# A change to a kernel

A Trainium2 kernel in raw Bass. Each change is traced through the code before it is run; then its result is given, and at the end why.

## The inputs

From the reference program:

~~~python
D_MODEL = 1024
BATCH = 1
SEQ = 1024
DEPTH = 1
DEC_BATCH = 1
DEC_SEQ = 32
PAST_LEN = 1024
CHUNK = 64
D_MIX = D_MODEL
D_RET = D_MIX // 2
H_RET = 4
DK_RET = D_RET // H_RET
DV_RET = DK_RET
D_CONV = D_MIX - D_RET
CONV_W = 3
D_IN = 4 * D_RET + 3 * D_CONV
ROPE_THETA = 10000.0
RMS_EPS = 1e-6
PEER_HEADS = 8
N_KEYS = 128
N_EXPERTS = N_KEYS * N_KEYS
PEER_TOPK = 16
D_KEY = 256
D_KEY_HALF = D_KEY // 2
PEER_BLOCK = 256
kernel_name = "hybrid_retention_shortconv_peer_stream_step"
_drawn_inputs = setup_inputs
def setup_inputs(seed: int = 0) -> dict:
    key = jax.random.key(seed)
    ks = jax.random.split(key, 16)
    nrm = jax.random.normal
    f32 = jnp.float32
    return {
        "x_prompt": nrm(ks[0], (BATCH, SEQ, D_MODEL), f32),
        "x_sample": nrm(ks[1], (DEC_BATCH, DEC_SEQ, D_MODEL), f32),
        "state_ret": nrm(ks[2], (DEPTH, DEC_BATCH, H_RET, DK_RET, DV_RET), f32),
        "state_conv": nrm(ks[3], (DEPTH, DEC_BATCH, CONV_W - 1, D_CONV), f32),
        "norm_mix_g": 1.0 + 0.02 * nrm(ks[4], (DEPTH, D_MODEL), f32),
        "w_in": nrm(ks[5], (DEPTH, D_MODEL, D_IN), f32) * D_MODEL ** -0.5,
        "conv_w": nrm(ks[6], (DEPTH, CONV_W, D_CONV), f32) * CONV_W ** -0.5,
        "w_out": nrm(ks[7], (DEPTH, D_MIX, D_MODEL), f32) * D_MIX ** -0.5,
        "norm_ffn_g": 1.0 + 0.02 * nrm(ks[8], (DEPTH, D_MODEL), f32),
        "peer_wq": nrm(ks[9], (DEPTH, D_MODEL, PEER_HEADS * D_KEY), f32) * D_MODEL ** -0.5,
        "peer_keys1": nrm(ks[10], (DEPTH, PEER_HEADS, N_KEYS, D_KEY_HALF), f32) * D_KEY_HALF ** -0.5,
        "peer_keys2": nrm(ks[11], (DEPTH, PEER_HEADS, N_KEYS, D_KEY_HALF), f32) * D_KEY_HALF ** -0.5,
        "peer_u": nrm(ks[12], (DEPTH, N_EXPERTS, D_MODEL), f32) * D_MODEL ** -0.5,
        "peer_v": nrm(ks[13], (DEPTH, N_EXPERTS, D_MODEL), f32) * PEER_HEADS ** -0.5,
        "norm_final_g": 1.0 + 0.02 * nrm(ks[14], (D_MODEL,), f32),
    }
def setup_inputs(seed=0):
    import zlib
    import numpy as np
    out = dict(_drawn_inputs(seed))
    spreads = {}
    factors = {'norm_ffn_g': 2.89, 'norm_final_g': 2.874}
    for name, (base, spread) in spreads.items():
        noise = np.random.default_rng([zlib.crc32(name.encode()), seed]).standard_normal(out[name].shape)
        drawn = base * np.exp(spread * noise) if base else spread * noise
        out[name] = __import__('jax').numpy.asarray(drawn.astype(out[name].dtype))
    for name, factor in factors.items():
        out[name] = (out[name] * factor).astype(out[name].dtype)
    return out
~~~

## The kernel

This version passes the check below. Parts that the changes do not touch are left out, as marked.

~~~python
from contextlib import ExitStack
import concourse.bass as bass
from concourse import mybir
F32 = mybir.dt.float32
I32 = mybir.dt.int32
U32 = mybir.dt.uint32
ALU = mybir.AluOpType
ACT = mybir.ActivationFunctionType
AX_X = mybir.AxisListType.X
P = 128
D = 1024
KC = D // P
SEQ = 1024
DEC = 32
TOK = SEQ + DEC
TILES = SEQ // P
SAMPLE = TILES
H = 4
RET = H * P
CH = (D - RET) // P
PH = 8
BLK = 2 * PH
NK = 128
TOPK = 16
STEPS = PH * TOPK
QUADS = P // DEC
TOTAL = TILES * STEPS + STEPS // QUADS
RING = 7
BUFFERS = 3
UNIT = 256
RET_UNITS = 4 * RET // UNIT
CONV_UNITS = 3 * CH
EPS = 1e-6
LOWEST = -3.0e38
GROUPS = [(0, 1), (2, 3, 4), (5, 6, 7, SAMPLE)]
# ... lines 36 to 38 left out
RET_EVERY = [4, 3, 3]
# ... lines 40 to 47 left out
LATER_AT = {4: (369, 11), 6: (654, 16), 7: (775, 10), SAMPLE: (856, 9)}
# ... lines 49 to 52 left out
QUADS_IN = 0
def rows_of(t):
    return P if t < SAMPLE else DEC
def group_of(t):
    return [j for j, tiles in enumerate(GROUPS) if t in tiles][0]
def width(j):
    return sum(rows_of(t) for t in GROUPS[j])
def column(t):
    return P * (t - GROUPS[group_of(t)][0])
def place(t):
    return GROUPS[group_of(t)].index(t)
def first_use_at(j):
    return FIRST_USE[j]
# ... lines 66 to 69 left out
def out_at(t):
    j = group_of(t)
    after = mix_at(SAMPLE) + 22 + 10 * place(t) if j == 2 else mix_at(t) + 22
    return max(after, conv_at(j) + CONV_EVERY[j] * CONV_UNITS + 2 + 10 * place(t))
# ... lines 74 to 89 left out
def outs_before_back(t):
    return sum(out_at(u) <= end_of(t) for u in range(TILES + 1))
# ... lines 92 to 98 stand in the diff
def x_turn(t):
    return [x[1:] for x in TURNS].index((t, "x"))
# ... lines 101 to 127 left out
        first, every = LATER_AT[t]
# ... lines 129 to 140 left out
def copied(n):
    return copies_before(PASSES[n][3] + 1)
def scores_before(slot):
    return sum(keys_at(h, t) < slot for h, t in SCORES)
def turns_before(slot):
    return sum(x[0] < slot for x in TURNS)
# ... lines 147 to 166 left out
def use_at(j, kind, unit, t=None):
    return [x[:3] for x in USES[j]].index((kind, unit, t))
# ... lines 169 to 172 left out
def taken_after(j, q):
    kind, _, t, slot = USES[j][q]
    if j == 0 and t == 1:
# ... lines 176 to 182 stand in the diff
def taken(j, q):
    flat = [x[0] for u in USES[:j] for x in u] + [x[0] for x in USES[j][:q + 1]]
    by_act = flat[-1] in ("ret", "C")
    return "act" if by_act else "dve", sum((k in ("ret", "C")) == by_act for k in flat)
# ... lines 187 to 214 left out
def layer_kernel(nc, xT, x, w_ret, w_conv, w_out, wq, keysT, uv, g_mix, g_ffn, g_fin, conv_par,
                 ret_state, cos_sin, decay_p, decay_s, edge_p, edge_s, block_decay, ident, sel, iota,
                 y, out_ret_p, out_ret_s, out_conv_p, out_conv_s):
    with ExitStack() as ctx:
        def sb(name, shape, dt=F32):
            return ctx.enter_context(nc.sbuf_tensor(name, shape, dt))
        def sem(name):
            return ctx.enter_context(nc.semaphore(name))
        wide = max(width(j) for j in range(len(GROUPS)))
        ring = sb("ring", [P, RING, 2 * D])
# ... lines 225 to 229 left out
        conv_out = sb("conv_out", [P, CH, wide])
        conv_tmp = sb("conv_tmp", [P, 2, wide + 4])
        turn = sb("turn", [P, 2 * D])
# ... lines 233 to 235 left out
        pairs_left = sb("pairs_left", [P, 2, 2 * NK])
        top_v = sb("top_v", [P, 2, TOPK])
        top_i = sb("top_i", [P, 2, TOPK], U32)
# ... lines 239 to 243 left out
        pick_f = sb("pick_f", [P, TOPK])
        idx = sb("idx", [P, 5, STEPS], I32)
# ... lines 246 to 248 left out
        xn = sb("xn", [P, 2, D])
# ... lines 250 to 253 left out
        ident_sb = sb("ident_sb", [P, P])
# ... lines 255 to 262 left out
        eps_sb = sb("eps_sb", [P, 1])
# ... lines 264 to 270 stand in the diff
        ret_o = rot[:, 0:H, :]
# ... lines 272 to 274 left out
        pairs = pairs_left[:, 0, :].rearrange("p (i j) -> p i j", i=TOPK)
# ... lines 276 to 281 stand in the diff
        def xnT_of_group(j):
            at = xn_in if j else turn
            return at[:, 0:KC * width(j)].rearrange("p (k c) -> p k c", k=KC)
        def qk_of(t):
            return qkvg[:, t % 3, 0:2 * RET] if t < SAMPLE else x1[:, 2, :]
# ... lines 287 to 294 left out
        def gatedT_of(t):
            return vg_of(t)[:, RET:].rearrange("p (h c) -> p h c", h=H) if t < SAMPLE else gatedT_s[:, :, :]
        def x1_of(t):
            return x1[:, t % 3, :] if t < SAMPLE else vg_of(5)
        def turned_of(t):
            return xn[:, t, :] if t < 2 else qk_of(t) if t < SAMPLE else vg_of(6)
        def scores_of(t, h):
            if t not in LATER:
                return scores[:, :, :]
            if t == 6:
                return qk_of(5 + h // 4)[:, h % 4 * 2 * NK:(h % 4 + 1) * 2 * NK].rearrange("p (s k) -> p s k", s=2)
            at = qkvg[:, 1, :] if t == SAMPLE else turn
# ... lines 307 to 312 stand in the diff
            return qk_of(t)
        def x_of(t):
            return x1_of(t) if residual_stays(t) else qk_of(t)
        def residual_in(eng, t):
            eng.wait_ge(x_in[t], 16)
# ... lines 318 to 320 left out
        x1_ps = ctx.enter_context(nc.psum_tensor("x1_ps", [P, D], F32))
        tp = ctx.enter_context(nc.psum_tensor("tp", [P, 2, 512], F32))
        mm = ctx.enter_context(nc.psum_tensor("mm", [P, 2, 512], F32))
# ... lines 324 to 330 left out
        def query_bank(n, s):
            w = pass_width(n)
# ... lines 333 to 338 stand in the diff
                return qT[:, s * 2 * P:s * 2 * P + w]
            return conv_tmp[:, 0, 0:w] if s else qT[:, 0:w]
        def xnT_of_first():
            return qk_of(0).rearrange("p (k c) -> p k c", k=KC)
        def xnT_of_pass(n):
            j, h, tiles = PASSES[n][:3]
            if tiles == (0,):
                return xnT_of_first()
            at = column(tiles[0])
            return xnT_of_group(j)[:, :, at:at + pass_width(n)]
        consts_in, w_out_in, keys_in, par_in, g_mix_in = (sem("consts_in"), sem("w_out_in"), sem("keys_in"),
                                                          sem("par_in"), sem("g_mix_in"))
# ... lines 351 to 357 stand in the diff
        x_ahead_in = {t: sem(f"x_ahead_in{t}") for t in range(4, TILES + 1)}
        last_ret_in, early_in = sem("last_ret_in"), sem("early_in")
        ret_in = [sem(f"ret_in{u}") for u in range(RING)]
        stream_in = [sem(f"stream_in{b}") for b in range(BUFFERS)]
        x_in = [sem(f"x_in{t}") for t in range(TILES + 1)]
# ... lines 363 to 366 left out
        x_squared, x_rooted, x_scaled = sem("x_squared"), sem("x_rooted"), sem("x_scaled")
        projected, act_took, dve_took = sem("projected"), sem("act_took"), sem("dve_took")
# ... lines 369 to 375 left out
        wout_done, x1_ready, x1_squared, xn_ready = (sem("wout_done"), sem("x1_ready"), sem("x1_squared"),
                                                     sem("xn_ready"))
        xnT_ready, xnT_copied = sem("xnT_ready"), sem("xnT_copied")
        queried, query_copied, keyed, keyed_copied = (sem("queried"), sem("query_copied"), sem("keyed"),
                                                      sem("keyed_copied"))
# ... lines 381 to 403 left out
        def started(*generators):
            return [[g, FIRST - 1] for g in generators]
        def bc(ap, axis, n):
            ap = ap.unsqueeze(axis)
            shape = list(ap.shape)
            shape[axis] = n
            return ap.broadcast_to(shape)
# ... lines 411 to 421 left out
        def _(sp):
# ... lines 423 to 433 stand in the diff
                        sp.dma_start(par[:, :, :], conv_par).then_inc(par_in, 16)
                for i in range(2):
                    sp.dma_start(last_ret[i], w_ret[RING][:, i * D:(i + 1) * D]).then_inc(last_ret_in, 16)
# ... lines 437 to 454 left out
            def used(i):
                kind, j, n = STREAM[i][2:]
# ... lines 457 to 463 stand in the diff
                    t, i = n
                    q = use_at(0, "ChB"[(2 * i + 1) % 3], 2 * i + 1, 1 if i >= CONV_UNITS // 4 else t)
# ... lines 466 to 515 left out
            def load_x(t):
                n = rows_of(t)
                rows = slice(t * P, t * P + n)
                if residual_stays(t):
# ... lines 520 to 526 stand in the diff
                    wait(sp, xn_placed, t - 4)
# ... lines 528 to 530 left out
                sp.dma_start(x1_of(t)[0:n, :], x[rows, :]).then_inc(x_in[t], 16)
# ... lines 532 to 564 left out
        def _(pool):
            for g in range(TOTAL):
                t, k = tile_of(g)
                if t == SAMPLE:
# ... lines 569 to 574 stand in the diff
                if g >= RING:
                    pool.wait_ge(slot_free, g - RING + 1)
                else:
                    pool.wait_ge(projected, use_at(0, "ret", g, 1) + 1)
                rows = idx[:, QUADS_IN if t == SAMPLE else t % 5, k:k + 1]
                pool.indirect_dma_start(ring[:, g % RING, :], None, uv,
# ... lines 581 to 588 stand in the diff
                n, r = rows_of(t), t
# ... lines 590 to 592 left out
                wait(act, x1_ready, (0, 1, GROUPS[2][0])[group_of(t)])
# ... lines 594 to 603 left out
            def projection(j):
                for q, (kind, unit, t, slot) in enumerate(USES[j]):
# ... lines 606 to 610 left out
                    if kind == "C":
# ... lines 612 to 617 left out
                        act.activation(gate_c[:, 0:w], bank[:, 0:w], ACT.Copy).then_inc(act_took, 1)
                        continue
                    n, at = rows_of(t), (unit % 4) * UNIT
                    if unit in (0, 4):
                        wait(act, x1_ready, GROUPS[j][0])
                        if t == SAMPLE and unit:
# ... lines 624 to 629 stand in the diff
                at = mix_at(t)
                yield at
                act.wait_ge(act_took, taken(j, use_at(j, "ret", RET_UNITS - 1, t))[1])
# ... lines 633 to 637 left out
                for i in range(2):
                    act.wait_ge(qkT_ready, 2 * r + i + 1)
                    act.activation(qkT[:, i * H:(i + 1) * H, 0:n],
                                   tp[:, i, :].rearrange("p (h c) -> p h c", h=H)[:, :, 0:n],
                                   ACT.Copy).then_inc(qkT_copied, 1)
                yield at + 16
# ... lines 644 to 650 stand in the diff
            def out(t):
                n, r, j = rows_of(t), t, group_of(t)
                at = out_at(t)
                yield at + 10
# ... lines 655 to 661 stand in the diff
                    act.activation(stat[:, 7:8], stat[:, 6:7], ACT.Identity, bias=eps_sb[:, :],
                                   scale=1.0 / D).then_inc(first_squared, 1)
                    yield FIRST_ROOT
                    act.wait_ge(x1_ready, 1)
                    act.wait_ge(first_squared, 2)
# ... lines 667 to 678 left out
                act.activation(stat[0:n, root:root + 1], stat[0:n, root:root + 1], ACT.Sqrt, bias=eps_sb[0:n, :],
                               scale=1.0 / D).then_inc(x1_squared, 1)
            def turn_round(c):
                slot, t, of = TURNS[c]
# ... lines 683 to 698 stand in the diff
                    act.wait_ge(silu_done, sum(mix_at(t) < copy_at(m) for t in range(TILES + 1)))
                    w = pass_width(m)
                    if m == 0:
                        for s in range(2):
                            act.wait_ge(queried, s + 1)
                            act.activation(queryT(m, s), query_bank(m, s), ACT.Copy).then_inc(query_copied, 1)
                        continue
                    act.wait_ge(queried, 2 * (m + 1))
                    act.wait_ge(first_keyed, 2)
                    wait(act, keyed, score(h, tiles[0]) - 1)
                    if w <= 2 * P:
                        act.activation(qT[:, :].rearrange("p (s c) -> p s c", s=2)[:, :, 0:w],
                                       mm[:, PASSES[m][5], :].rearrange("p (s c) -> p s c", s=2)[:, :, 0:w],
                                       ACT.Copy).then_inc(query_copied, 1)
                    else:
                        for s in range(2):
                            act.activation(queryT(m, s), query_bank(m, s), ACT.Copy).then_inc(query_copied, 1)
            def score_copies():
                for c, (h, t) in enumerate(SCORES):
                    if c == 0:
                        continue
                    n = rows_of(t)
                    yield scores_at(h, t)
                    act.wait_ge(keyed, c)
                    if t not in LATER:
                        wait(act, scores_read, prompt(h, t))
                    scored = tp[0:n, c % 2, 0:2 * NK].rearrange("p (s k) -> p s k", s=2)
                    if PASSES[pass_of(h, t)][2] == (0,):
                        act.wait_ge(first_rooted, 1)
                        act.activation(scores_of(t, h), scored, ACT.Copy, scale=stat[:, 5:6]).then_inc(keyed_copied, 1)
                        continue
                    act.activation(scores_of(t, h)[0:n, :, :], scored, ACT.Copy).then_inc(keyed_copied, 1)
            def exponentials():
                for t, first, last in GATES:
                    n = rows_of(t)
                    yield choose_at(last, t) + 6
                    act.wait_ge(exp_in, pick(last, t) + 1)
                    g = gate[0:n, t % 5, first * TOPK:(last + 1) * TOPK]
                    if (t, last) == (0, 0):
                        act.wait_ge(first_rooted, 1)
                        act.activation(g, g, ACT.Exp, scale=stat[:, 5:6]).then_inc(exp_done, 1)
                        continue
                    act.activation(g, g, ACT.Exp).then_inc(exp_done, 1)
            def quads():
                yield QUADS_AT
                y_stored(act, 6)
                act.wait_ge(xn_ready, SAMPLE + 1)
                for q in range(QUADS):
                    act.activation(xn[q * DEC:(q + 1) * DEC, SAMPLE % 2, :], turned_of(SAMPLE)[0:DEC, :],
                                   ACT.Copy).then_inc(quads_xn, 1)
            def finish(t):
# ... lines 750 to 767 left out
                act.activation(xn[0:n, t % 2, :], x1_ps[0:n, :], ACT.Square,
                               accum_out=stat[0:n, 6:7]).then_inc(sum_squared, 1)
                yield sum_root_at(t)
                act.wait_ge(sum_squared, 2 * t + 1)
                act.activation(stat[0:n, 6:7], stat[0:n, 6:7], ACT.Sqrt, bias=eps_sb[0:n, :],
                               scale=1.0 / D).then_inc(sum_squared, 1)
            programs = started(*[finish(t) for t in range(TILES + 1)],
# ... lines 775 to 781 stand in the diff
                act.wait_ge(dotted, g + 1)
                d = dots[:, g % RING:g % RING + 1]
# ... lines 784 to 792 left out
                act.activation(w, d, ACT.Copy,
                               scale=gate[:, QUADS_IN if t == SAMPLE else t % 5, k:k + 1]).then_inc(weighed, 1)
                act.wait_ge(weighed, g + 1)
                v = ring[:, g % RING, D:2 * D]
                act.activation(v, v, ACT.Copy, scale=w).then_inc(scaled, 1)
                advance(programs, g)
            for slot in range(TOTAL, LAST + 1):
                advance(programs, slot)
        @block.tensor
# ... lines 802 to 808 stand in the diff
                    return None
                if kind == "wq" and j < 2:
                    pe.wait_ge(early_in, 16 * (j + 1))
                    return turn[:, :]
                if kind == "wq" and j == 2:
                    pe.wait_ge(early_in, 64)
# ... lines 815 to 818 left out
            def projection(j):
                xnj = xn_of_group(j)
                w = width(j)
                for q, (kind, unit, t, slot) in enumerate(USES[j]):
# ... lines 823 to 834 left out
                    if kind == "ret":
                        if t == GROUPS[j][0] or j == 0:
                            weight = item_in("ret", j, unit, t)
                            if weight is None:
                                weight = [last_ret[k // 4][:, k % 4 * UNIT:(k % 4 + 1) * UNIT] for k in range(KC)]
                            else:
                                weight = [weight[:, k * UNIT:(k + 1) * UNIT] for k in range(KC)]
                        n, at = rows_of(t), column(t)
                        for k in range(KC):
# ... lines 844 to 849 stand in the diff
                        if j == 0:
                            pe.wait_ge(xnT_copied, 2 * x_turn(t) + 2)
# ... lines 852 to 857 stand in the diff
                            if unit % 2 == 0:
                                item = item_in("conv", j, unit // 2)
                            columns = slice(0, w)
# ... lines 861 to 868 stand in the diff
                at = mix_at(t)
# ... lines 870 to 890 left out
                for h in range(H):
                    yield at + 9 + h
                    v = vg_of(t)[0:n, h * P:(h + 1) * P]
                    pe.matmul(mm[0:n, 0, h * P:(h + 1) * P], decayed_of(t)[0:n, h, 0:n], v, start=True, stop=True)
# ... lines 895 to 901 stand in the diff
                ins.then_inc(gatedT_ready, 1)
            def w_out_of(j, k):
                if k < KEPT:
                    return w_out_sb[:, k, :]
                if j == 0:
                    return parked[k - KEPT]
                return item_in("wout", j, (k - KEPT) // 2)[:, k % 2 * D:(k % 2 + 1) * D]
            def out(t):
                n, r, j = rows_of(t), t, group_of(t)
                at = out_at(t)
                for k in range(KC):
                    yield at + k
                    if k == 0:
                        pe.wait_ge(gatedT_copied, r + 1)
                        pe.wait_ge(dve_took, taken_all(j)[1])
                        wait(pe, x1_ready, r)
                        wait(pe, y_ready, sums_before_out(t))
                    lhsT = gatedT_of(t)[:, k, 0:n] if k < H else conv_out[:, k - H, column(t):column(t) + n]
                    for i in range(2):
                        ins = pe.matmul(x1_ps[0:n, i * 512:(i + 1) * 512], lhsT,
# ... lines 922 to 941 stand in the diff
                if of == "xn":
                    pe.wait_ge(xn_ready, t + 1)
                wait(pe, xnT_copied, 2 * c)
                scores_left_tp(scores_before(slot))
                retained = [t0 for t0 in range(TILES + 1) if mix_at(t0) + 15 <= slot]
                if retained:
# ... lines 948 to 969 stand in the diff
                        pe.wait_ge(dve_took, by_dve)
                    if pass_width(m) > 2 * P:
                        by_act, by_dve = taken_all(j)
                        pe.wait_ge(act_took, by_act)
                        pe.wait_ge(dve_took, by_dve)
# ... lines 975 to 991 stand in the diff
                            ins = pe.matmul(query_bank(m, s), weight[s][:, k, :], xnT_of_pass(m)[:, k, :],
                                            start=(k == 0), stop=(k == KC - 1))
                        ins.then_inc(queried, 1)
# ... lines 995 to 998 left out
            def scoring():
                for c, (h, t) in enumerate(SCORES):
# ... lines 1001 to 1006 stand in the diff
                            pe.matmul(tp[:, s, 0:NK], queryT(m, s), keys_sb[:, s, :],
                                      start=True, stop=True).then_inc(first_keyed, 1)
                        continue
                    pe.wait_ge(query_copied, copied(m))
                    pe.wait_ge(xnT_copied, 2 * turns_before(keys_at(h, t)))
# ... lines 1012 to 1018 left out
                    ins.then_inc(keyed, 1)
# ... lines 1020 to 1026 stand in the diff
            def back(t):
                n = rows_of(t)
                yield end_of(t) + 1
                if t < SAMPLE:
                    pe.wait_ge(sum_copied, t + 1)
                pe.wait_ge(x1_ready, outs_before_back(t))
                wait(pe, y_ready, t)
                total_T = sum_T[t] if t < SAMPLE else folded_T
                for c in range(KC):
                    if t == SAMPLE and c % 4 == 0:
# ... lines 1037 to 1043 stand in the diff
                               *[turn_round(c) for c in range(len(TURNS))], queries(), scoring())
            for slot in range(FIRST, 0):
# ... lines 1046 to 1071 left out
        def _(dve):
            done = [0]
            def op(ins):
                ins.then_inc(dve_op, 1)
                done[0] += 1
            def settle():
                dve.wait_ge(dve_op, done[0])
            dve.memset(eps_sb[:, :], EPS).then_inc(eps_set, 1)
            dve.memset(state_p[:, :, :], 0.0).then_inc(state_set, 1)
            op(dve.memset(new_tail[:, :, 0, :], 0.0))
# ... lines 1082 to 1087 stand in the diff
                for i in range(2):
                    cols = slice(i * D // 2, (i + 1) * D // 2)
                    dve.tensor_scalar(x_hat_of(t)[0:n, cols], x_of(t)[0:n, cols], stat[0:n, 9:10], None,
# ... lines 1091 to 1098 stand in the diff
                    dve.wait_ge(xnT_ready, 2 * c + i + 1)
                    dve.tensor_tensor(xn_of_group(j)[:, i * 4:(i + 1) * 4, column(t):column(t) + n],
                                      tp[:, i, :].rearrange("p (h c) -> p h c", h=4)[:, :, 0:n],
                                      bc(g_mix_sb[:, i * 4:(i + 1) * 4], 2, n), ALU.mult).then_inc(xnT_copied, 1)
# ... lines 1103 to 1151 left out
            def retention(t):
# ... lines 1153 to 1215 left out
                dve.scalar_tensor_tensor(o, o, 0.5, g.rearrange("p (h c) -> p h c", h=H),
                                         ALU.mult, ALU.mult).then_inc(gated, 1)
            def out(t):
                n, r, j = rows_of(t), t, group_of(t)
                at = out_at(t)
# ... lines 1221 to 1244 stand in the diff
                yield x1_root_at(t) + 1
# ... lines 1246 to 1271 left out
            def first_choice():
                yield choose_at(0, 0)
                half = TOPK // 2
                few = left[:, 0:half * half]
                few_hot = pairs_left[:, 0, 0:2 * half * half]
                for s in range(2):
                    dve.wait_ge(first_keyed, s + 1)
                    values, scored = top_v[:, s, 0:half], tp[:, s, 0:NK]
                    op(dve.max(values, scored))
# ... lines 1281 to 1286 stand in the diff
                op(dve.tensor_copy(top_f[:, 1, 0:half], top_i[:, 1, 0:half]))
# ... lines 1288 to 1301 left out
                op(dve.tensor_tensor(few4, few4, bc(top_f[:, :, 0:half], 1, half), ALU.mult))
# ... lines 1303 to 1309 stand in the diff
                    dve.wait_ge(first_read, s + 1)
# ... lines 1311 to 1391 left out
            def quads():
                yield QUADS_AT
                steps = STEPS // QUADS
                dve.wait_ge(chosen, PH * (TILES + 1))
                dve.wait_ge(gate_ready, len(GATES))
                for q in range(QUADS):
                    rows, cols = slice(q * DEC, (q + 1) * DEC), slice(q * steps, (q + 1) * steps)
                    dve.tensor_copy(idx[rows, QUADS_IN, 0:steps], idx[0:DEC, SAMPLE % 5, cols]).then_inc(quads_idx, 1)
                    dve.tensor_copy(gate[rows, QUADS_IN, 0:steps], gate[0:DEC, SAMPLE % 5, cols]).then_inc(quads_gate, 1)
# ... lines 1401 to 1443 left out
    half = P // 2
# ... lines 1445 to 1449 left out
    scale = P ** -0.5
# ... lines 1451 to 1472 left out
    w_ret = by_chunk[:, :, 0:4 * RET].reshape(KC, P, -1, UNIT).transpose(2, 1, 0, 3).reshape(-1, P, KC * UNIT)
# ... lines 1474 to 1485 left out
        g_mix=a(norm_mix_g)[0].reshape(KC, P).T,
# ... lines 1487 to 1509 left out
~~~

## The check

Each version is built for the chip and then run in the instruction-level simulator with its race detector on. The run must end, and the outputs must be finite and agree with the reference within bounds. A version can fail by a data race, a semaphore race, a deadlock, NaN or inf, wrong values, a read of memory that it has not written, or a refusal by the build. The simulator fills memory that was never written with NaN and refuses most reads of bytes that still belong to an earlier tile.

## Change 1, to the kernel above

~~~diff
--- before.py
+++ after.py
@@ -92,7 +92,7 @@
 def sums_before_out(t):
     return sum(end_of(u) < out_at(t) for u in range(TILES + 1))
 TURNS = [(x_turn_at(t), t, "x") for t in range(TILES + 1)]
-TURNS += [(out_at(0) + 10, 0, "first"), (33, 0, "xn"), (out_at(1) + 13, 1, "xn")]
+TURNS += [(33, 0, "xn"), (out_at(1) + 13, 1, "xn")]
 for j in range(1, len(GROUPS)):
     TURNS += [(out_at(GROUPS[j][-1]) + 12 + 3 * place(t), t, "xn") for t in GROUPS[j]]
 TURNS.sort()
@@ -176,7 +176,7 @@
         return 16 if slot == -139 else 1
     return RET_EVERY[j] if kind == "ret" else CONV_EVERY[j]
 def ret_step(slot, k):
-    return 0 if slot > -139 or k < 4 else 15
+    return 0 if slot > -139 or k < 1 else 15
 def taken_at(slot):
     kinds = [x[0] in ("ret", "C") for x in USES[0] if x[3] < slot]
     return sum(kinds), len(kinds) - sum(kinds)
@@ -264,7 +264,7 @@
         g_mix_sb = sb("g_mix_sb", [P, KC])
         par = sb("par", [P, CH, 5])
         new_tail = sb("new_tail", [P, CH, 2, 2])
-        stat = sb("stat", [P, 14 + TILES + 1])
+        stat = sb("stat", [P, 14 + TILES + 2])
         rot = turn[:, 0:D].rearrange("p (g c) -> p g c", g=2 * H)
         swap = turn[:, D:2 * D].rearrange("p (g c) -> p g c", g=2 * H)
         qkT = swap
@@ -276,6 +276,9 @@
         left = pairs_left[:, 1, :]
         hot = pairs_left[:, :, :].rearrange("p a b -> p (a b)")
         sum_T = [xn[:, t % 2, :].rearrange("p (k t) -> p k t", k=KC) for t in range(TILES + 1)]
+        first_rstd = stat[:, 14 + TILES + 1:14 + TILES + 2]
+        first_hat = xn[:, 0, :].rearrange("p (k c) -> p k c", k=KC)
+        ones, rstd_diag = pairs_left[:, 0, 0:P], pairs_left[:, 0, P:2 * P]
         folded_T = xn[:, 1, 0:KC * DEC].rearrange("p (k t) -> p k t", k=KC)
         def xn_of_group(j):
             return xn_in[:, 0:KC * width(j)].rearrange("p (k c) -> p k c", k=KC)
@@ -307,6 +310,7 @@
             return at[:, h * 2 * NK:(h + 1) * 2 * NK].rearrange("p (s k) -> p s k", s=2)
         last_ret = [g_fin_sb[:, :], x1[:, 2, :]]
         parked = [qkvg[:, 2, 0:D], qkvg[:, 2, D:], xn_in[:, KC * width(0):KC * width(0) + D], xn[:, 1, :]]
+        FIRST_PARTS = [(0, D // 2), (D // 2, 3 * D // 4), (3 * D // 4, D)]
         def cs_of(t):
             return state_s[:, 0:2, :] if t == 1 else cs_sb[:, :, :]
         def x_hat_of(t):
@@ -333,6 +337,10 @@
             if n == 0 and s:
                 return x1_ps[:, 0:w]
             return mm[:, PASSES[n][5], s * 2 * P:s * 2 * P + w] if w <= 2 * P else mm[:, s, 0:w]
+        def first_out_bank(i):
+            return [x1_ps[:, 0:D // 2], x1_ps[:, D // 2:3 * D // 4], mm[:, 1, 0:D // 4]][i]
+        def first_turn_bank(i):
+            return [tp[:, 0, :], tp[:, 1, 0:D // 4], mm[:, 1, D // 4:D // 2]][i]
         def queryT(n, s):
             w = pass_width(n)
             if w <= 2 * P:
@@ -351,7 +359,9 @@
         ident_in, g_ffn_in, g_fin_in = sem("ident_in"), sem("g_ffn_in"), sem("g_fin_in")
         eps_set, root_table = sem("eps_set"), sem("root_table")
         state_set, warmed = sem("state_set"), sem("warmed")
-        x1_half, first_squared, xn_half = sem("x1_half"), sem("first_squared"), sem("xn_half")
+        x1_part, first_squared, xn_part = sem("x1_part"), sem("first_squared"), sem("xn_part")
+        first_turned, first_copied = sem("first_turned"), sem("first_copied")
+        best_first, first_row, first_hat_ready = sem("best_first"), sem("first_row"), sem("first_hat_ready")
         first_keyed, first_read, chosen_first = sem("first_keyed"), sem("first_read"), sem("chosen_first")
         first_rooted = sem("first_rooted")
         last_table = sem("last_table")
@@ -423,11 +433,12 @@
             def load_first():
                 yield FIRST
                 sp.dma_start(x1[:, 0, :], x[0:P, :]).then_inc(x_in[0], 16)
-                for u in range(RING):
+                for i in range(2):
+                    sp.dma_start(ring[:, 0, i * D:(i + 1) * D], w_ret[0][:, i * D:(i + 1) * D]).then_inc(ret_in[0], 16)
+                for u in range(1, RING):
                     sp.dma_start(ring[:, u, :], w_ret[u]).then_inc(ret_in[u], 16)
-                    if u == 1:
+                    if u == 3:
                         sp.dma_start(x1[:, 1, :], x[P:2 * P, :]).then_inc(x_in[1], 16)
-                    if u == 3:
                         sp.dma_start(cs_sb[:, :, :], cos_sin[0:P, :, :]).then_inc(cs_in, 16)
                         for dst, src in CONSTS:
                             sp.dma_start(dst, src).then_inc(consts_in, 16)
@@ -457,7 +468,7 @@
                 if kind == "wq":
                     return pass_end(j) - 1, queried, 2 * (j + 1)
                 if kind == "wout":
-                    return out_at(GROUPS[j][-1]) + KC, wout_done, GROUPS[j][-1] + 2
+                    return out_at(GROUPS[j][-1]) + KC, wout_done, GROUPS[j][-1] + 3
                 if kind == "ret":
                     q = use_at(j, "ret", n, GROUPS[j][-1])
                 elif j == 0:
@@ -520,7 +531,7 @@
                     return
                 if t == SAMPLE:
                     yield out_at(5) + KC + 2
-                    sp.wait_ge(wout_done, 5 + 2)
+                    sp.wait_ge(wout_done, 5 + 3)
                 elif t in (4, 7):
                     yield end_of(t - 4) + 2
                     sp.wait_ge(sum_started, sums_before_x1(t))
@@ -569,6 +580,8 @@
                     if k == 0:
                         pool.wait_ge(quads_idx, QUADS)
                 elif g == 0:
+                    pool.wait_ge(best_first, 1)
+                elif g == 1:
                     pool.wait_ge(chosen_first, 1)
                 elif k % TOPK == (TOPK // 2 if t == 0 and k < TOPK else 0):
                     pool.wait_ge(chosen, pick(k // TOPK, t) + 1)
@@ -581,8 +594,8 @@
                                         bass.IndirectOffsetOnAxis(ap=rows, axis=0)).then_inc(landed[g % RING], 16)
         @block.scalar
         def _(act):
+            act.dma_start(g_mix_sb[:, :], g_mix).then_inc(g_mix_in, 16)
             act.dma_start(ident_sb[:, :], ident).then_inc(ident_in, 16)
-            act.dma_start(g_mix_sb[:, :], g_mix).then_inc(g_mix_in, 16)
             act.wait_ge(eps_set, 1)
             act.activation(stat[:, 8:9], eps_sb[:, :], ACT.Sqrt).then_inc(root_table, 1)
             def norm(t):
@@ -624,6 +637,11 @@
                             act.wait_ge(sum_started, 4)
                             act.wait_ge(xn_placed, 2)
                     dst = qk_of(t) if unit < 4 else vg_of(t)
+                    if t == 0:
+                        act.wait_ge(x_scaled, 1)
+                        act.activation(dst[:, at:at + UNIT], bank[:, 0:UNIT], ACT.Copy,
+                                       scale=first_rstd).then_inc(act_took, 1)
+                        continue
                     act.activation(dst[0:n, at:at + UNIT], bank[0:n, 0:UNIT], ACT.Copy).then_inc(act_took, 1)
             def retention(t):
                 n, r, j = rows_of(t), t, group_of(t)
@@ -644,7 +662,7 @@
                 act.wait_ge(ret_squared, r + 1)
                 act.activation(stat[0:n, 0:H], stat[0:n, 0:H], ACT.Sqrt, bias=eps_sb[0:n, :],
                                scale=1.0 / P).then_inc(ret_rooted, 1)
-                yield at + 20 if t else out_at(0) - 1
+                yield at + 20 if t else out_at(0) - 6
                 act.wait_ge(gatedT_ready, r + 1)
                 act.activation(gatedT_of(t)[:, :, 0:n], mm[:, 0, :].rearrange("p (h c) -> p h c", h=H)[:, :, 0:n],
                                ACT.Copy).then_inc(gatedT_copied, 1)
@@ -655,7 +673,7 @@
                 if r == 0:
                     half = D // 2
                     junk = vg_of(t)[:, 0:RET]
-                    act.wait_ge(x1_half, 1)
+                    act.wait_ge(x1_part, 1)
                     act.activation(junk, x1_of(t)[:, 0:half], ACT.Square,
                                    accum_out=stat[:, 6:7]).then_inc(first_squared, 1)
                     act.wait_ge(first_squared, 1)
@@ -683,16 +701,18 @@
                 n = rows_of(t)
                 if of == "x":
                     return
-                if of == "xn":
-                    dst = xnT_of_group(group_of(t))[:, :, column(t):column(t) + n]
-                else:
-                    dst = xnT_of_first()
+                dst = xnT_of_group(group_of(t))[:, :, column(t):column(t) + n]
                 for i in range(2):
                     yield slot + 2 + i
                     act.wait_ge(xnT_ready, 2 * c + i + 1)
                     act.activation(dst[:, i * 4:(i + 1) * 4, :],
                                    tp[:, i, :].rearrange("p (h c) -> p h c", h=4)[:, :, 0:n],
                                    ACT.Copy).then_inc(xnT_copied, 1)
+            def first_turn():
+                yield out_at(0) + 11
+                for i, (a, b) in enumerate(FIRST_PARTS):
+                    act.wait_ge(first_turned, i + 1)
+                    act.activation(qk_of(0)[:, a:b], first_turn_bank(i), ACT.Copy).then_inc(first_copied, 1)
             def queries():
                 for m, (j, h, tiles, *_) in enumerate(PASSES):
                     yield copy_at(m)
@@ -775,7 +795,7 @@
                                *[norm(t) for t in range(TILES + 1)], *[projection(j) for j in range(len(GROUPS))],
                                *[stage(t) for t in range(TILES + 1) for stage in (retention, out)],
                                *[turn_round(c) for c in range(len(TURNS))],
-                               queries(), score_copies(), exponentials(), quads())
+                               first_turn(), queries(), score_copies(), exponentials(), quads())
             for slot in range(FIRST, 0):
                 advance(programs, slot)
             for g in range(TOTAL):
@@ -802,7 +822,7 @@
         def _(pe):
             def item_in(kind, j, n, t=None):
                 if kind == "ret" and j == 0 and n < RING:
-                    pe.wait_ge(ret_in[n], 16)
+                    pe.wait_ge(ret_in[n], 16 if n or t == 0 else 32)
                     return ring[:, n, :]
                 if kind == "ret" and j == 0:
                     pe.wait_ge(last_ret_in, 32)
@@ -844,6 +864,8 @@
                             yield slot + (ret_step(slot, k) if j == 0 and t else k // 3)
                             if k in (0, KC // 2):
                                 pe.wait_ge(xnT_copied, 2 * x_turn(t) + 1 + k // (KC // 2))
+                            if (j, unit, t, k) == (0, 0, 0, KC // 2):
+                                pe.wait_ge(ret_in[0], 32)
                             ins = pe.matmul(bank[0:n, 0:UNIT], xnj[:, k, at:at + n], weight[k],
                                             start=(k == 0), stop=(k == KC - 1))
                     else:
@@ -852,6 +874,8 @@
                             again = t and unit < CONV_UNITS // 2
                             item = item_in("conv", 0, (1 if again else 0, unit // 2))
                             columns = slice(t * P, (t + 1) * P)
+                            if t == 0:
+                                pe.wait_ge(first_hat_ready, 1)
                         else:
                             if unit == 0:
                                 pe.wait_ge(xnT_copied, 2 * x_turn(GROUPS[j][-1]) + 2)
@@ -861,8 +885,9 @@
                         item4 = item.rearrange("p (u k n) -> p u k n", u=2, k=KC)
                         for k in range(KC):
                             yield slot + (k // 3 if j or t == 0 else 0)
+                            moving = first_hat[:, k, :] if (j, t) == (0, 0) else xnj[:, k, columns]
                             ins = pe.matmul(bank[:, 0:columns.stop - columns.start], item4[:, unit % 2, k, :],
-                                            xnj[:, k, columns], start=(k == 0), stop=(k == KC - 1))
+                                            moving, start=(k == 0), stop=(k == KC - 1))
                     ins.then_inc(projected, 1)
             def retention(t):
                 n, r, j = rows_of(t), t, group_of(t)
@@ -895,7 +920,7 @@
                     pe.matmul(tp[0:n, 0, h * P:(h + 1) * P], qkT[:, h, 0:n], state_of(t)[:, h, :], start=True, stop=True)
                     ins = pe.matmul(tp[:, 1, h * P:(h + 1) * P], k_dec_of(t)[0:n, h, :], v, start=True, stop=True)
                 ins.then_inc(ret_ready, 1)
-                yield at + 18 if t else out_at(0) - 2
+                yield at + 18 if t else out_at(0) - 7
                 pe.wait_ge(gated, r + 1)
                 for h in range(H):
                     ins = pe.transpose(mm[:, 0, h * P:h * P + n], ret_o[0:n, h, :], ident_sb[0:n, 0:n])
@@ -922,20 +947,49 @@
                                         w_out_of(j, k)[:, i * 512:(i + 1) * 512], start=(k == 0), stop=(k == KC - 1))
                 ins.then_inc(wout_done, 1)
             def first_out():
+                weight = turn[:, :].rearrange("p (b k n) -> p b k n", b=2, k=KC)
+                def part(i):
+                    a, b = FIRST_PARTS[i]
+                    for k in range(KC):
+                        if i == 0 and k == H:
+                            pe.wait_ge(dve_took, taken(0, use_at(0, "B", CONV_UNITS - 1, 0))[1])
+                        lhsT = gatedT_of(0)[:, k, :] if k < H else conv_out[:, k - H, 0:P]
+                        ins = pe.matmul(first_out_bank(i), lhsT, w_out_of(0, k)[:, a:b],
+                                        start=(k == 0), stop=(k == KC - 1))
+                    ins.then_inc(wout_done, 1)
+                def turned(i):
+                    a, b = FIRST_PARTS[i]
+                    pe.wait_ge(xn_part, i + 1)
+                    for k in range(a // P, b // P):
+                        ins = pe.transpose(first_turn_bank(i)[:, k * P - a:(k + 1) * P - a],
+                                           turned_of(0)[:, k * P:(k + 1) * P], ident_sb[:, :])
+                    ins.then_inc(first_turned, 1)
+                def query(i):
+                    a, b = FIRST_PARTS[i]
+                    pe.wait_ge(first_copied, i + 1)
+                    for s in range(2):
+                        for k in range(a // P, b // P):
+                            ins = pe.matmul(query_bank(0, s), weight[:, s, k, :], xnT_of_first()[:, k, :],
+                                            start=(k == 0), stop=(k == KC - 1))
+                        if i == 2:
+                            ins.then_inc(queried, 1)
                 yield out_at(0)
                 pe.wait_ge(w_out_in, 16 * (1 + len(parked)))
                 pe.wait_ge(gatedT_copied, 1)
-                pe.wait_ge(dve_took, taken(0, use_at(0, "B", CONV_UNITS - 1, 0))[1])
-                for i in range(2):
-                    for k in range(KC):
-                        lhsT = gatedT_of(0)[:, k, :] if k < H else conv_out[:, k - H, 0:P]
-                        ins = pe.matmul(x1_ps[:, i * 512:(i + 1) * 512], lhsT,
-                                        w_out_of(0, k)[:, i * 512:(i + 1) * 512], start=(k == 0), stop=(k == KC - 1))
-                    ins.then_inc(wout_done, 1)
+                part(0)
+                part(1)
+                turned(0)
+                part(2)
+                turned(1)
+                pe.wait_ge(early_in, 16)
+                query(0)
+                turned(2)
+                query(1)
+                query(2)
             def turn_round(c):
                 slot, t, of = TURNS[c]
                 n = rows_of(t)
-                src = x_hat_of(t) if of == "x" else turned_of(t)
+                src = x1_of(0) if c == 0 else x_hat_of(t) if of == "x" else turned_of(t)
                 yield slot
                 if c == 0:
                     pe.wait_ge(ident_in, 16)
@@ -948,22 +1002,21 @@
                     pe.wait_ge(ret_squared, max(retained) + 1)
                 for i in range(2):
                     yield slot + i
-                    if of == "x":
+                    if c == 0:
+                        pe.wait_ge(x_in[0], 16)
+                    elif of == "x":
                         pe.wait_ge(x_scaled, 2 * t + i + 1)
-                    if of == "first":
-                        pe.wait_ge(xn_half, i + 1)
                     for k in range(4 * i, 4 * i + 4):
                         ins = pe.transpose(tp[:, i, k % 4 * P:k % 4 * P + n], src[0:n, k * P:(k + 1) * P],
                                            ident_sb[0:n, 0:n])
                     ins.then_inc(xnT_ready, 1)
             def queries():
                 for m, (j, h, tiles, slot, pace, _) in enumerate(PASSES):
+                    if m == 0:
+                        continue
                     yield slot
-                    pe.wait_ge(xnT_copied, 2 * turns_before(slot) - (m == 0))
-                    if m == 0:
-                        pe.wait_ge(keys_in, 16)
-                    else:
-                        pe.wait_ge(query_copied, copied(m - 1))
+                    pe.wait_ge(xnT_copied, 2 * turns_before(slot))
+                    pe.wait_ge(query_copied, copied(m - 1))
                     if j == 0 and m in (2, 3):
                         by_act, by_dve = taken_at(0)
                         pe.wait_ge(act_took, by_act)
@@ -975,17 +1028,6 @@
                     item = item_in("wq", m, h)
                     weight = last_ret if item is None else [item[:, s * D:(s + 1) * D] for s in range(2)]
                     weight = [w.rearrange("p (k n) -> p k n", k=KC) for w in weight]
-                    if m == 0:
-                        for half in range(2):
-                            if half:
-                                pe.wait_ge(xnT_copied, 2 * turns_before(slot))
-                            for s in range(2):
-                                for k in range(half * KC // 2, (half + 1) * KC // 2):
-                                    ins = pe.matmul(query_bank(m, s), weight[s][:, k, :], xnT_of_pass(m)[:, k, :],
-                                                    start=(k == 0), stop=(k == KC - 1))
-                                if half:
-                                    ins.then_inc(queried, 1)
-                        continue
                     for s in range(2):
                         for k in range(KC):
                             yield slot + (KC * s + k) // pace
@@ -1001,6 +1043,7 @@
                     n, m = rows_of(t), pass_of(h, t)
                     yield keys_at(h, t)
                     if c == 0:
+                        pe.wait_ge(keys_in, 16)
                         pe.wait_ge(xnT_copied, 2 * turns_before(keys_at(h, t)))
                         for s in range(2):
                             pe.wait_ge(query_copied, s + 1)
@@ -1020,7 +1063,7 @@
             def warm_up():
                 yield FIRST
                 pe.wait_ge(state_set, 1)
-                for i in range(6):
+                for i in range(4):
                     ins = pe.matmul(tp[:, 1, :], state_p[:, 0, :], state_p[:, :, :].rearrange("p h c -> p (h c)"),
                                     start=True, stop=True)
                 ins.then_inc(warmed, 1)
@@ -1037,7 +1080,11 @@
                         pe.wait_ge(folded, c // 4 + 1)
                     ins = pe.transpose(x1_ps[0:n, c * P:(c + 1) * P], total_T[:, c, :], ident_sb[:, :])
                 ins.then_inc(sum_back, 1)
-            programs = started(warm_up(), *[back(t) for t in range(TILES + 1)],
+            def rstd_row():
+                yield first_use_at(0) + 2 * RET_EVERY[0] - 1
+                pe.wait_ge(x_scaled, 2)
+                pe.matmul(x1_ps[:, 0:P], ones, rstd_diag, start=True, stop=True).then_inc(first_row, 1)
+            programs = started(warm_up(), rstd_row(), *[back(t) for t in range(TILES + 1)],
                                *[projection(j) for j in range(len(GROUPS))],
                                *[retention(t) for t in range(TILES + 1)],
                                first_out(), *[out(t) for t in range(1, TILES + 1)],
@@ -1082,6 +1129,27 @@
             def norm(t):
                 n, r, j, c = rows_of(t), t, group_of(t), x_turn(t)
                 yield x_turn_at(t) - 1
+                if r == 0:
+                    op(dve.memset(ones, 1.0))
+                    for i in range(2):
+                        if i == 0:
+                            dve.wait_ge(g_mix_in, 16)
+                        dve.wait_ge(xnT_ready, i + 1)
+                        dve.tensor_tensor(xn_of_group(0)[:, i * 4:(i + 1) * 4, 0:P],
+                                          tp[:, i, :].rearrange("p (h c) -> p h c", h=4),
+                                          bc(g_mix_sb[:, i * 4:(i + 1) * 4], 2, P), ALU.mult).then_inc(xnT_copied, 1)
+                    dve.wait_ge(x_rooted, 1)
+                    dve.reciprocal(first_rstd, stat[:, 10:11]).then_inc(x_scaled, 1)
+                    dve.wait_ge(x_scaled, 1)
+                    dve.wait_ge(ident_in, 16)
+                    settle()
+                    dve.tensor_scalar(rstd_diag, ident_sb[:, :], first_rstd, None, ALU.mult).then_inc(x_scaled, 1)
+                    yield first_use_at(0) + 2 * RET_EVERY[0]
+                    dve.wait_ge(first_row, 1)
+                    dve.wait_ge(xnT_copied, 2)
+                    dve.tensor_tensor(first_hat, xn_of_group(0)[:, :, 0:P], bc(x1_ps[:, 0:P], 1, KC),
+                                      ALU.mult).then_inc(first_hat_ready, 1)
+                    return
                 dve.wait_ge(x_rooted, r + 1)
                 op(dve.reciprocal(stat[0:n, 9:10], stat[0:n, 10 + place(t):11 + place(t)]))
                 settle()
@@ -1091,8 +1159,6 @@
                                       ALU.mult).then_inc(x_scaled, 1)
                 for i in range(2):
                     yield x_turn_at(t) + 2 + i
-                    if r == 0 and i == 0:
-                        dve.wait_ge(g_mix_in, 16)
                     wait(dve, projected, USES_BEFORE[j])
                     if j > 1:
                         dve.wait_ge(queried, 2 * passes_before(first_use_at(j)))
@@ -1221,24 +1287,24 @@
                 yield at + 9
                 if r == 0:
                     x1t = x1_of(t)
-                    for i in range(2):
-                        cols = slice(i * D // 2, (i + 1) * D // 2)
+                    for i, (a, b) in enumerate(FIRST_PARTS):
+                        cols = slice(a, b)
                         dve.wait_ge(wout_done, i + 1)
-                        dve.tensor_tensor(x1t[:, cols], x1t[:, cols], x1_ps[:, cols],
-                                          ALU.add).then_inc(x1_ready if i else x1_half, 1)
+                        dve.tensor_tensor(x1t[:, cols], x1t[:, cols], first_out_bank(i),
+                                          ALU.add).then_inc(x1_ready if i == 2 else x1_part, 1)
                         if i == 0:
                             dve.wait_ge(g_ffn_in, 16)
-                        dve.wait_ge(x1_ready if i else x1_half, 1)
+                        dve.wait_ge(x1_ready if i == 2 else x1_part, 1 if i == 2 else i + 1)
                         dve.tensor_tensor(turned_of(t)[:, cols], x1t[:, cols], g_ffn_sb[:, cols],
-                                          ALU.mult).then_inc(xn_half, 1)
+                                          ALU.mult).then_inc(xn_part, 1)
                     yield FIRST_ROOT
                     dve.wait_ge(x1_squared, 2)
                     dve.reciprocal(stat[:, 5:6], stat[:, 4:5]).then_inc(first_rooted, 1)
                     dve.wait_ge(first_rooted, 1)
-                    dve.wait_ge(xnT_ready, 2 * TURNS.index((out_at(0) + 10, 0, "first")) + 2)
+                    dve.wait_ge(first_turned, 3)
                     dve.tensor_scalar(turned_of(t), turned_of(t), stat[:, 5:6], None, ALU.mult).then_inc(xn_ready, 1)
                     return
-                dve.wait_ge(wout_done, r + 2)
+                dve.wait_ge(wout_done, r + 3)
                 residual_in(dve, t)
                 x1t = x1_of(t)[0:n, :]
                 dve.tensor_tensor(x1t, x1t, x1_ps[0:n, :], ALU.add).then_inc(x1_ready, 1)
@@ -1281,6 +1347,10 @@
                     settle()
                     op(dve.max_index(top_i[:, s, 0:half], values, scored))
                 settle()
+                op(dve.scalar_tensor_tensor(pick_f[:, 0:1], top_i[:, 0, 0:1], float(NK), top_i[:, 1, 0:1],
+                                            ALU.mult, ALU.add))
+                settle()
+                dve.tensor_copy(idx[:, 0, 0:1], pick_f[:, 0:1]).then_inc(best_first, 1)
                 op(dve.tensor_tensor(few.rearrange("p (i j) -> p i j", i=half), bc(top_v[:, 0, 0:half], 2, half),
                                      bc(top_v[:, 1, 0:half], 1, half), ALU.add))
                 op(dve.tensor_single_scalar(top_f[:, 0, 0:half], top_i[:, 0, 0:half], float(NK), ALU.mult))
@@ -1303,7 +1373,7 @@
                 settle()
                 op(dve.tensor_reduce(pick_f[:, 0:half], few_hot.rearrange("p (k b) -> p k b", k=half), AX_X, ALU.add))
                 settle()
-                dve.tensor_copy(idx[:, 0, 0:half], pick_f[:, 0:half]).then_inc(chosen_first, 1)
+                dve.tensor_copy(idx[:, 0, 1:half], pick_f[:, 1:half]).then_inc(chosen_first, 1)
                 for s in range(2):
                     values, scored, rest = top_v[:, s, :], tp[:, s, 0:NK], left[:, s * NK:(s + 1) * NK]
                     dve.match_replace(rest, values[:, 0:8], scored, LOWEST).then_inc(first_read, 1)
~~~

### Trace

1. The hunks in order.
- `TURNS` loses `(out_at(0) + 10, 0, "first")`.
- `ret_step` changes when k≥1 is issued at slot -139.
- `stat` gains one column. `first_rstd`, `first_hat` (`xn[:, 0, :]`), `ones` and `rstd_diag` (`pairs_left[:, 0]`) are named.
- `FIRST_PARTS` (512, 256, 256 columns), `first_out_bank` and `first_turn_bank` map onto `x1_ps`, `tp` and `mm` bank 1.
- Semaphores `x1_part`, `xn_part`, `first_turned`, `first_copied`, `best_first`, `first_row` and `first_hat_ready` appear.
- `load_first` splits `w_ret[0]` into two DMAs, both on `ret_in[0]`. `x[P:2P]` moves to u == 3.
- `wout_done` thresholds rise by one (SP used, SP x load, DVE out).
- Pool gates g=0 on `best_first` and g=1 on `chosen_first`.
- ACT loads `g_mix` first, scales tile 0's projection by `first_rstd`, shifts the gatedT slots, and gains `first_turn`.
- PE: `item_in` waits 16 or 32, tile 0 conv reads `first_hat`, `first_out` is rewritten, `turn_round` c=0 transposes raw x, `queries` skips m=0, scoring takes the `keys_in` wait, the warm-up is shorter, `rstd_row` is added.
- DVE: `norm(0)`, `out(0)` and `first_choice` are rewritten.

2. Space and columns. `stat` was 14+9=23 columns and becomes 24. `first_rstd` is column 23, the new one. Growth is 4 bytes per partition; no sum is needed.

3. Raw transposition of tile 0. PE waits `x_in[0]` 16, then transposes `x1_of(0)` into `tp[:, 0]` and `tp[:, 1]`, raising `xnT_ready` to 1 and 2. DVE waits `xnT_ready, i + 1`, multiplies by `g_mix_sb` after `g_mix_in` 16, and raises `xnT_copied` to 1 and 2. ret matmuls for t=0 wait `2 * x_turn(0) + 1` = 1 at k=0 and 2 at k=4. The counts agree.

4. Is rstd applied correctly? The ret bank has tokens on partitions, and `scale=first_rstd` is one value per token. ACT waits `x_scaled, 1`, which the reciprocal raises. For conv the tokens are columns: `ones` transposed times `rstd_diag` puts rstd[c] in every row of column c. `bc(x1_ps[:, 0:P], 1, KC)` is [128, 8, 128], the shape of `first_hat`. One PSUM input only, legal for VectorE. `settle()` before `rstd_diag` covers the memset of `ones`; PE then waits `x_scaled, 2`. Tile 0 still contributes two to `x_scaled`, so tile 1's 2*1+1=3 holds.

5. Does conv for tile 0 read `first_hat` too early? `pe.wait_ge(first_hat_ready, 1)` stands with the item, and DVE raises it in the write. The circle DVE→PE→DVE is open: `rstd_row` waits only `x_scaled`, before DVE's yield. It closes, subject to the slots of left-out lines.

6. `first_out` by hand.
- part(0) fills `x1_ps` bank 0, `wout_done`=1; part(1) fills columns 512:768, in bank 1, `wout_done`=2.
- DVE adds part 0 (`x1_part`=1), multiplies (`xn_part`=1).
- turned(0) waits that and writes `tp` bank 0. ACT copies it, `first_copied`=1.
- part(2) writes `mm[:, 1, 0:256]`, `wout_done`=3. DVE reads it before `xn_part`=3, for which turned(2) waits before it writes `mm[:, 1, 256:512]`.
- query(0) waits `first_copied` 1, so DVE has left `x1_ps` bank 0, the bank of `query_bank(0, 1)`.
- query(2) waits `first_copied` 3 and raises `queried` to 1 and 2.

DVE's second wait is `x1_part` 2, its third `x1_ready` 1; they match the increments.

7. Question: does turned(2) clear bits under an open query accumulation? A transpose clears the whole bank's bits. `query_bank(0, 0)` is `mm[:, PASSES[0][5], 0:128]`. With bank 0 there is no meeting; with bank 1 query(1) would overwrite query(0)'s sum. `PASSES` is left out, so this stays open and is not counted as found.

8. Stuck engines in that block? ACT's `out(0)` at `out_at(0)+10` waits `x1_part` 1, which needs part(0) and DVE only. `first_turn` at +11 then copies. DVE's three parts wait only on PE; PE waits on `first_copied` from ACT. DVE's `first_turned, 3` comes after its own `xn_part` 3. No cycle appears.

9. `wout_done`. Tile 0 raised it twice, now three times; tile r ends at r+3. DVE, SP `used` and the `t == SAMPLE` load all moved by one. The removed index `TURNS.index((..., "first"))` is replaced by `first_turned, 3`. The remaining turn counts derive from `TURNS` itself.

10. `first_choice`. Rank 0 of both halves is the best pair, so `top_i[:, 0, 0]*128 + top_i[:, 1, 0]` is its expert, at most 16383, exact in fp32. `settle()` precedes the copy into `idx[:, 0, 0:1]`, which raises `best_first`. Pool reads column 0 after it, and columns 1 to 7 after `chosen_first`, which now writes `1:half`. The later reduce overwrites `pick_f[:, 0]` after the copy and several settled DVE operations.

11. The split load. SP issues, with no wait between:
`sp.dma_start(ring[:, 0, i * D:(i + 1) * D], ...).then_inc(ret_in[0], 16)` for i=0 and 1. Both are in flight together on one semaphore, which climbs to 32. PE's first use is `pe.wait_ge(ret_in[n], 16 if n or t == 0 else 32)`: n=0, t=0 gives 16. It then reads k=0..3, columns 0:1024 of slot 0, the bytes of the i=0 DMA.

12. Does 16 prove that i=0 landed? Each DMA has 128 partitions, so 16 engines each post +1 separately. Engines 0 to 14 may finish both halves' shares while engine 15 has finished none: the count is past 16 with part of i=0 missing. The Trainium skill's DMA page states this case: two DMAs in flight sharing one semaphore let the earlier wait pass on the later one's increments, and completion is not FIFO per issuing engine. Issuing both from SP closes nothing.

13. Is there another barrier before k=0? The other printed waits are `xnT_copied` 1 (x, another DMA) and possibly lines left out in the projection; none shown concerns `ret_in[0]`. The wait to 32 stands at `k == KC // 2`, after the first four matmuls. The printed `last_ret_in`, with two DMAs, is waited at its full 32, and `w_out_in` at `16 * (1 + len(parked))`. The intermediate 16 on `ret_in[0]` therefore is a wait that different increments can meet.

14. Weighing. The arithmetic, counts and bank handovers of the new chain hold as printed. Step 7 is open on an unseen bank number. The fault of steps 11 to 13 comes at the first projection, before any other new access, and concerns the semaphore itself: the unordered increments of two DMAs can satisfy the wait for 16. The data race behind it is the consequence. The forecast is a semaphore race on `ret_in[0]`; a pass is possible only if the detector treats DMAs of one queue as finishing in order.

Verdict before the run: it fails with a semaphore race (chance of passing: 27 in 100).

### Result

The version failed with a semaphore race.

~~~text
SemaphoreRace: PE (I-11925) waits for semaphore $132 ret_in0 >= 16, which can be met by SP (I-53) (incremented it to 16) and also by SP (I-54) (incremented it to 32): on hardware the wait may pass after either.
~~~

## Why change 1 failed

Another version passed the same check. Against the failing version:

~~~diff
--- before.py
+++ after.py
@@ -360,6 +360,7 @@
         eps_set, root_table = sem("eps_set"), sem("root_table")
         state_set, warmed = sem("state_set"), sem("warmed")
         x1_part, first_squared, xn_part = sem("x1_part"), sem("first_squared"), sem("xn_part")
+        ret_half_in = sem("ret_half_in")
         first_turned, first_copied = sem("first_turned"), sem("first_copied")
         best_first, first_row, first_hat_ready = sem("best_first"), sem("first_row"), sem("first_hat_ready")
         first_keyed, first_read, chosen_first = sem("first_keyed"), sem("first_read"), sem("chosen_first")
@@ -434,7 +435,7 @@
                 yield FIRST
                 sp.dma_start(x1[:, 0, :], x[0:P, :]).then_inc(x_in[0], 16)
                 for i in range(2):
-                    sp.dma_start(ring[:, 0, i * D:(i + 1) * D], w_ret[0][:, i * D:(i + 1) * D]).then_inc(ret_in[0], 16)
+                    sp.dma_start(ring[:, 0, i * D:(i + 1) * D], w_ret[0][:, i * D:(i + 1) * D]).then_inc(ret_in[0] if i else ret_half_in, 16)
                 for u in range(1, RING):
                     sp.dma_start(ring[:, u, :], w_ret[u]).then_inc(ret_in[u], 16)
                     if u == 3:
@@ -822,7 +823,7 @@
         def _(pe):
             def item_in(kind, j, n, t=None):
                 if kind == "ret" and j == 0 and n < RING:
-                    pe.wait_ge(ret_in[n], 16 if n or t == 0 else 32)
+                    pe.wait_ge(ret_half_in if (n, t) == (0, 0) else ret_in[n], 16)
                     return ring[:, n, :]
                 if kind == "ret" and j == 0:
                     pe.wait_ge(last_ret_in, 32)
@@ -865,7 +866,7 @@
                             if k in (0, KC // 2):
                                 pe.wait_ge(xnT_copied, 2 * x_turn(t) + 1 + k // (KC // 2))
                             if (j, unit, t, k) == (0, 0, 0, KC // 2):
-                                pe.wait_ge(ret_in[0], 32)
+                                pe.wait_ge(ret_in[0], 16)
                             ins = pe.matmul(bank[0:n, 0:UNIT], xnj[:, k, at:at + n], weight[k],
                                             start=(k == 0), stop=(k == KC - 1))
                     else:
~~~

`load_first` now sends `w_ret[0]` as two DMAs, and both carry `.then_inc(ret_in[0], 16)`. SP issues them with no wait between, so `ret_in[0]` climbs to 32 while both may be in flight. For n=0, t=0, PE's `16 if n or t == 0 else 32` waits for 16, then reads k=0..3 of slot 0, columns 0:1024, which the first DMA writes. The message names exactly this wait and both SP instructions, I-53 and I-54.

The deciding rule is in the message and in the Trainium skill's DMA page. A DMA's engines each post +1 as they finish, and two DMAs in flight on one semaphore can fill a count before the earlier has landed; being issued in order on SP does not help. Only 32 would mean that both are in.

The repair declares `ret_half_in`, gives it to the first DMA, has PE wait on it at 16 for (0, 0), and lowers both later waits on `ret_in[0]`, the one at `k == KC // 2` and the one for tile 1, from 32 to 16. Each semaphore then has one DMA behind it, so this is a cure. In the passing kernel one DMA filled slot 0 and 16 was its full count.

A chip would be exposed too: the page reports stale partitions in one test program on trn2 from this pattern. This kernel on a chip was not run.

The trace in hindsight. The forecast was right. Steps 11 to 13 decided it: two DMAs of 16 on one semaphore, a wait of 16, and no other printed wait that covers the first half. The 30 increments implied by step 12 (15 engines, two DMAs) do pass 16.

Step 7 states "A transpose clears the whole bank's bits" without a condition: the Trainium skill's PSUM page says this, whatever the flag, of 1- or 2-byte transposes. The tensors here are F32, so the clearing depends on the transpose carrying `first_mm`, which no printed line shows. Its bank number rested on the left-out `PASSES`. Step 5's slots rested on unseen lines as well. The repaired version keeps both places unchanged and passes, which settles them for the simulator only. Step 14 is false in "before any other new access": the first projection's matmuls wait for `xnT_copied`, so the new transposition of raw x and its product with `g_mix_sb` come before them. Two smaller slips: in step 1 `ret_step` moves only k=1 to 3, since k=4 and up already had 15, and in step 8 DVE also waits for the load behind `g_ffn_in`. None of these touches the verdict. The trace named no second fault.

To carry over. When a change splits one load into several DMAs so that a consumer can start on the first part, check that no two of them in flight share a semaphore that is waited at less than their full total.
